# A change to a kernel

A Trainium2 kernel in raw Bass. Each change is traced through the code before it is run; then its result is given, and at the end why.

## The inputs

From the reference program:

~~~python
D_MODEL = 1024
BATCH = 1
SEQ = 256
DEPTH = 1
CONV_CH = 512
CONV_WIDTH = 31
N_HEADS = 8
N_KV_HEADS = 2
HEAD_DIM = 64
WINDOW = 128
ATTN_BLOCK = 128
N_GROUPS = 4
EXPERTS_PER_GROUP = 8
N_EXPERTS = N_GROUPS * EXPERTS_PER_GROUP
EXPERT_TOP_K = 2
D_FF_EXPERT = 512
MOE_BLOCK = 128
NORM_EPS = 1e-6
Q_DIM = N_HEADS * HEAD_DIM
KV_DIM = N_KV_HEADS * HEAD_DIM
IN_COLS = 2 * CONV_CH + Q_DIM + 2 * KV_DIM + 2 * D_MODEL
GRID_W = 64
CTX_LEN = 256
EPS = 1e-6
AXIS_ROPE_DIM = HEAD_DIM // 2
ROPE_THETA = 10000.0
Q_BLOCK = 128
HY_DIM = D_MODEL // 2
HY_ORDER = 2
HY_SHORT = 3
HY_EMB_BANDS = 16
HY_EMB_DIM = 1 + 2 * HY_EMB_BANDS
HY_FFN = 64
HY_FAST_DECAY = 0.3
HY_SLOW_DECAY = 1.5
HY_TARGET = 1e-2
Q_DIM_2 = N_HEADS * HEAD_DIM
KV_DIM_2 = N_KV_HEADS * HEAD_DIM
HY_COLS = (HY_ORDER + 1) * HY_DIM
GATE_COLS = 2 * D_MODEL
IN_COLS_2 = Q_DIM_2 + 2 * KV_DIM_2 + HY_COLS + GATE_COLS
PEER_HEADS = 8
PEER_N_KEYS = 128
PEER_N_EXPERTS = PEER_N_KEYS * PEER_N_KEYS
PEER_DK = 256
def setup_inputs(seed=0):
    out = dict(first_inputs(seed))
    for name, value in second_inputs(seed + 1).items():
        if name != "x":
            out[name + "_2"] = value
    return out
def setup_inputs(seed=0):
    import zlib
    import numpy as np
    out = dict(_drawn_inputs(seed))
    spreads = {}
    factors = {'g_mix': 2.696,
     'ln_conv_b': 3.033,
     'sinks': 3.08,
     'b_group': 4.952,
     'b_expert': 3.096,
     'norm_mix_g_2': 5.067,
     'norm_ffn_g_2': 23.96,
     'q_norm_g_2': 23.706,
     'k_norm_g_2': 27.862,
     'hy_conv_b_2': 4.854,
     'hf_b1_2': 5.451,
     'hf_b2_2': 5.047,
     'hf_b3_2': 3.728,
     'hf_freq_2': 8.0,
     'final_norm_g_2': 7.849,
     'b_dw': 3.029,
     'ln_conv_g': 4.182}
    for name, (base, spread) in spreads.items():
        noise = np.random.default_rng([zlib.crc32(name.encode()), seed]).standard_normal(out[name].shape)
        drawn = base * np.exp(spread * noise) if base else spread * noise
        out[name] = __import__('jax').numpy.asarray(drawn.astype(out[name].dtype))
    for name, factor in factors.items():
        out[name] = (out[name] * factor).astype(out[name].dtype)
    return out
~~~

## The kernel

This version passes the check below. Parts that the changes do not touch are left out, as marked.

~~~python
from contextlib import ExitStack
import collections
import itertools
import numpy as np
import concourse.bass as bass
from concourse import mybir
P = 128
F32 = mybir.dt.float32
I32 = mybir.dt.int32
U32 = mybir.dt.uint32
ALU = mybir.AluOpType
ACT = mybir.ActivationFunctionType
AX = mybir.AxisListType
T = 256
NT = T // P
D = 1024
KD = D // P
# ... lines 18 to 34 left out
GROUP = 32
# ... lines 36 to 41 left out
def shape_constants():
# ... lines 43 to 52 left out
    cs = np.stack([np.cos(ang), np.sin(ang)])
    low = cs[:, :, 0:P]
    c["c_dft"] = low.reshape(2, P, NT, P).transpose(1, 0, 2, 3).astype(np.float32).copy()
    c["c_idft"] = (low / T).reshape(2, P, NT, P).transpose(3, 2, 0, 1).reshape(P, 2 * NT, P).astype(np.float32).copy()
    row, col = np.arange(T) // 64, np.arange(T) % 64
# ... lines 58 to 74 left out
def build(nc, A, out):
    ctx = ExitStack()
    with ctx:
        def sb(name, shape, dt=F32):
# ... lines 79 to 84 left out
        scratch = sb("scratch", [P, NT, D])
        tok2 = sb("tok2", [P, NT, D])
        actT = sb("actT", [P, KD, T])
# ... lines 88 to 98 left out
        before = sb("before", [P, P])
# ... lines 100 to 129 left out
        mtmp = {"a": arena1[:, 0:1024].rearrange("p (b c) -> p b c", b=2)}
        normjunk = arena1[:, 0:2 * D].rearrange("p (a d) -> p a d", d=D)
        qjunk = qT[:, :, :].rearrange("p c t -> p (c t)").unsqueeze(1).to_broadcast([P, NT, D])
        mergedT = tok2[:, :, :].rearrange("p a (c t) -> p (a c) t", t=T)
        filt = spec[:, :, :, :, :].rearrange("p o m a c -> p a (o m) c")
        decay = tok2[:, :, :].rearrange("p a (m c) -> p a m c", m=2)
        fsmall = arena2[0:64, 0:2048].rearrange("p (a t) -> p a t", t=T)
        feat = arena2[0:33, 2048:2304]
        w1s = arena2[0:33, 2304:2368]
        w23 = arena2[0:64, 2368:2496].rearrange("p (a n) -> p a n", a=2)
        fcopy = arena2[64:128, 4 * T:5 * T]
        absb = arena2[:, 0:2048].rearrange("p (g c) -> p g c", c=CH)
        ctxr = arena2[:, 2048:4096].rearrange("p (a d) -> p a d", d=D)
        mrow = attnT[:, :, :].rearrange("p c t -> p (c t)").rearrange("p (b n) -> p b n", n=512)
        ctxw = arena1[:, 2176:4224].rearrange("p (k n) -> p k n", k=KD)
        grow = arena1[:, 1024:1536]
        sg1 = arena1[:, 2176:4224].rearrange("p (i c) -> p i c", c=512)
        kvt = qT[:, :, :].rearrange("p c t -> p (c t)")
        kflat = kdup[:, :, :].rearrange("p a t -> p (a t)")
        prm = kflat[:, 0:384].rearrange("p (a t) -> p a t", t=P)
        prmD = kflat[0:4, 384:448]
        crow = kflat[0:16, 512:640]
        zeros = kdup[:, 0, T:2 * T]
        rt = arena2[:, 0:1024]
        yrow = tok2[0:BOTH, 0, :]
        xT = arena1[:, 0:KD * BOTH].rearrange("p (k c) -> p k c", k=KD)
        hidT = arena1[:, 1024:1024 + 4 * BOTH].rearrange("p (k c) -> p k c", k=4)
        silu = arena1[0:BOTH, 1536:2048]
        hrow = arena1[0:BOTH, 2048:2560]
        pairx = arena2[:, 1280:1536].rearrange("p (t c) -> p t c", t=NT)
        pairw = arena2[:, 1536:1792].rearrange("p (t c) -> p t c", t=NT)
        wtmp = arena2[:, 1024:1280].rearrange("p (t c) -> p t c", t=NT)
        pairT = arena2[:, 1792:2048]
        xcols = scratch[:, :, :].rearrange("p t (k q) -> p t k q", k=KD)
        xperm = scratch[:, :, :].rearrange("p t (k q) -> p t q k", k=KD)
        hcols = hrow.rearrange("p (k q) -> p k q", k=4)
        hperm = hrow.rearrange("p (k q) -> p q k", k=4)
        xgain = sb("xgain", [P, KD])
        MIX_BANK = {(0, 0): 3, (0, 1): 4, (1, 0): 7, (1, 1): 2}
        zs = arena1[:, 0:3072].rearrange("p (c t) -> p c t", t=T)
        y1T, hyoT = zs[:, 4:8, :], zs[:, 8:12, :]
        hpad = arena1[:, 3072:3072 + 4 * (T + 2)].rearrange("p (b c t) -> p b c t", b=2, c=2)
        qtok = arena2[:, 0:1024].rearrange("p (a c) -> p a c", a=NT)
        ktok = arena2[:, 1024:1280].rearrange("p (a c) -> p a c", a=NT)
        sq = arena2[:, 1280:2304].rearrange("p (a c) -> p a c", a=NT)
        rtmp = arena2[:, 2304:3328].rearrange("p (a c) -> p a c", a=NT)
        prob_rooms = [arena2[:, 0:1024], arena2[:, 1024:2048], arena2[:, 2048:3072], arena2[:, 3072:4096],
                      arena1[:, 3072:4096], arena2[:, 1024:2048], arena2[:, 2048:3072], arena2[:, 3072:4096]]
        prob2 = [room[:, 512 * r:512 * (r + 1)] for room in prob_rooms for r in range(2)]
        pT2 = scratch[:, :, :].rearrange("p a (u c) -> p (a u) c", c=512)
        half_dft = dft[:, :, :, :].rearrange("p a t c -> p (a t c)")[:, 0:512].rearrange("p (a t c) -> p a t c", a=2, t=NT)
        siderow = idft[:, :, :].rearrange("p a t -> p (a t)")[:, 512:1024]
        half_idft = idft[:, :, :].rearrange("p a t -> p (a t)")[:, 0:512].rearrange("p (k t) -> p k t", t=P)
        vtime = arena2[:, 0:1024].rearrange("p (a c) -> p a c", a=NT)
        Usb = ring[:, 5, 0:2048].rearrange("p (k c) -> p k c", c=CH)
        Y = ring[:, 5, 2048:4096].rearrange("p (k c) -> p k c", c=CH)
        prod = scratch[:, 1, :]
        g1row = spec[:, 1, :, :, :].rearrange("p a b c -> p (a b c)")[:, 1024:2048]
        keyraw = arena1[:, 0:2048].rearrange("p (a h d) -> p a h d", a=2, d=P)
        gbias = scratch[0:1, :, :].rearrange("p a (b n) -> p (a b) n", n=512)
        gfrow = attnT[:, :, :].rearrange("p c t -> p (c t)")
        pqT = arena2[:, :].rearrange("p (c t) -> p c t", t=T)
        keysT = spec[:, 0, :, :, :].rearrange("p a b c -> p (a b c)").rearrange("p (c n) -> p c n", n=P)
        cand = spec[:, 1, :, :, :].rearrange("p a b c -> p (a b c)")
        S = arena1[:, 0:4096].rearrange("p (t c n) -> p t c n", t=NT, n=P)
        qflat = qT[:, :, :].rearrange("p c t -> p (c t)")
        aflat = attnT[:, :, :].rearrange("p c t -> p (c t)")
        top_v = qflat[:, 0:512].rearrange("p (t c k) -> p t c k", t=NT, k=PTOP)
        top_i = qflat[:, 512:1024].bitcast(U32).rearrange("p (t c k) -> p t c k", t=NT, k=PTOP)
        top_f = kflat[:, 0:512].rearrange("p (t c k) -> p t c k", t=NT, k=PTOP)
        best = kflat[:, 512:768].rearrange("p (t h k) -> p t h k", t=NT, k=PTOP)
        where = kflat[:, 768:1024].bitcast(U32).rearrange("p (t n) -> p t n", t=NT)
        wi = rel[:, 0:64].bitcast(U32).rearrange("p (t n) -> p t n", t=NT)
        wf = rel[:, 64:128].rearrange("p (t n) -> p t n", t=NT)
        dots = aflat[:, 0:256].rearrange("p (t n) -> p t n", t=NT)
        gates = aflat[:, 256:512].rearrange("p (t n) -> p t n", t=NT)
        rowid = aflat[:, 512:768].bitcast(I32).rearrange("p (t n) -> p t n", t=NT)
        rowf = aflat[:, 768:1024].rearrange("p (t n) -> p t n", t=NT)
        rowbufs = [dft[:, :, :, :].rearrange("p a t c -> p (a t c)"), idft[:, :, :].rearrange("p a t -> p (a t)")]
        rowbufs += [ring[:, 0, r * D:(r + 1) * D] for r in range(4)] + [ring[:, 4, r * D:(r + 1) * D] for r in range(4)]
# ... lines 210 to 216 stand in the diff
        diag = arena2[:, :].rearrange("p (i c) -> p i c", c=P)
        row_of, last_use, uses = [], {}, collections.Counter()
        for n in range(len(TURNS) * GROUP):
            b = ROW_ORDER[n] if n < len(ROW_ORDER) else min(last_use, key=last_use.get)
            uses[b] += 1
            row_of.append((b, uses[b], last_use.get(b)))
            last_use[b] = n
        def row_place(table, j, i):
            b, use, before_ = row_of[TURNS.index((table, j)) * GROUP + i]
            return b, use
        def awaited(n):
            m = n - (6 if n < 64 else 10)
            return None if m < 0 else row_place(*TURNS[m // GROUP], m % GROUP)
        def on_vector(j, i):
            return i % 2 == 1 and (j == LAST - 1 or (j == LAST and i < GROUP - 4))
        picks_on = {eng: list(itertools.accumulate([0] + [int(on_vector(j, i) == (eng == "vector")) for j in range(LAST + 1) for i in range(GROUP)]))
                    for eng in ("vector", "tensor")}
        def sums_to(j, i):
            return picks_on["tensor"][GROUP * j + i + 1]
        def adds_to(j, i):
            return picks_on["vector"][GROUP * j + i + 1]
        def row_reader(n):
            table, j = TURNS[n // GROUP]
            i = n % GROUP
            if table == "u":
                return "dotted", GROUP * j + i + 1
            if on_vector(j, i):
                return "added", adds_to(j, i)
            return "summed", sums_to(j, i)
        gate_rows = nc.dram_tensor("gate_rows", (1, 2 * D), F32, kind="Internal").ap()
        bank_full = [sem(f"bank_full{b}") for b in range(8)]
        bank_read = [sem(f"bank_read{b}") for b in range(8)]
        piece_in = [sem(f"piece_in{s}") for s in range(SLOTS)]
        piece2_in = [sem(f"piece2_in{s}") for s in range(SLOTS)]
        prm_in = sem("prm_in")
        const_in = sem("const_in")
        ctx_in = sem("ctx_in")
        dec_in = sem("dec_in")
        act_step = sem("act_step")
        dve_step = sem("dve_step")
        pe_step = sem("pe_step")
        events = {}
        def ev(name):
            if name not in events:
                events[name] = sem(name)
            return events[name]
        def kpiece(w, c0, n=512):
            return w[:, c0:c0 + n].rearrange("(k p) n -> p k n", p=P)
        w_in, w_in2, ada = A["w_in"][0], A["w_in_2"][0], A["ada_w_2"][0]
        ada_groups = ((0, 1, 2, 3), (6, 7, 8, 9), (4, 5, 10, 11))
        GATE_ROWS = 2
        g0 = 3 * CH + 2 * KV * HD
        ada_of = [[(f"ada{j}", kpiece(ada, 512 * j)) for j in js] for js in ada_groups]
        pieces = [("wa", kpiece(w_in, 0)), ("wg", kpiece(w_in, CH)), ("wq", kpiece(w_in, 2 * CH)),
                  ("wkv", kpiece(w_in, 3 * CH, 2 * KV * HD)), ("filt4", A["hf_w4_2"][0]),
                  ("g00", kpiece(w_in, g0)), ("g01", kpiece(w_in, g0 + 512))]
        pieces += ada_of[0] + [("o0", A["w_conv_out"][0].rearrange("(k p) n -> p k n", p=P))] + ada_of[1]
        pieces += [("g10", kpiece(w_in, g0 + D)), ("g11", kpiece(w_in, g0 + D + 512))]
        pieces += ada_of[2]
        pieces += [("o1", A["w_attn_out"][0].rearrange("(k p) n -> p k n", p=P)),
                   ("wo0", kpiece(A["w_out"][0], 0)), ("wo1", kpiece(A["w_out"][0], 512))]
        order1 = (0, 1, 2, 3, 4, 5, 0, 1, 2, 3, 4, 5, 0, 1, 2, 3, 4, 5, 0, 1, 2, 3, 4, 5, 0)
        place1 = {n: (order1[i], order1[:i + 1].count(order1[i])) for i, (n, _) in enumerate(pieces)}
        base_use = [order1.count(s) for s in range(SLOTS)]
        h0 = CH + 2 * KV * HD
        g2 = h0 + 3 * CH
        pieces2 = [("q", kpiece(w_in2, 0), 0), ("kv", kpiece(w_in2, CH, 2 * KV * HD), 1),
                   ("hy0", kpiece(w_in2, h0), 2), ("hy1", kpiece(w_in2, h0 + CH), 3), ("hy2", kpiece(w_in2, h0 + 2 * CH), 4),
                   ("g00", kpiece(w_in2, g2), 0), ("g01", kpiece(w_in2, g2 + 512), 1),
                   ("g10", kpiece(w_in2, g2 + D), 2), ("g11", kpiece(w_in2, g2 + D + 512), 3),
                   ("o0", A["w_attn_out_2"][0].rearrange("(k p) n -> p k n", p=P), 4),
                   ("o1", A["w_hy_out_2"][0].rearrange("(k p) n -> p k n", p=P), 0),
                   ("wo0", kpiece(A["w_out_2"][0], 0), 1), ("wo1", kpiece(A["w_out_2"][0], 512), 2),
                   ("pq0", kpiece(A["peer_wq_2"][0], 0), 3), ("pq1", kpiece(A["peer_wq_2"][0], 512), 5),
                   ("pq3", kpiece(A["peer_wq_2"][0], 1536), 1), ("pq2", kpiece(A["peer_wq_2"][0], 1024), 2)]
        place2 = {n: (slot, [m for m, _, o in pieces2 if o == slot].index(n) + 1) for n, _, slot in pieces2}
        prm_rows, r = [], 0
        for nm in ("g_mix", "b_dw", "ln_conv_g", "ln_conv_b", "norm_mix_g_2", "norm_ffn_g_2", "g_ffn", "hy_conv_w_2", "hy_conv_b_2", "hy_skip_2"):
            flat = A[nm][0].rearrange("j (r c) -> (j r) c", c=P) if nm in ("hy_conv_w_2", "hy_skip_2") else A[nm][0].rearrange("(r c) -> r c", c=P)
            prm_rows.append((prm[r:r + flat.shape[0], 0, :], flat))
# ... lines 297 to 325 left out
        def full(eng, name):
            b, n = groups[name]
            eng.wait_ge(bank_full[b], n)
            return psum[:, b, :]
# ... lines 330 to 334 left out
        def _(pe):
# ... lines 336 to 403 left out
            proj_T("wa", pview(place1, "wa"), actT, KD, 2)
# ... lines 405 to 414 left out
            proj_T("wg", pview(place1, "wg"), actT, KD, 2)
            sine_layer(1)
            proj_T("wa", pview(place1, "wa"), actT, KD, 4, 2)
            sine_layer(2)
            proj_T("wg", pview(place1, "wg"), actT, KD, 4, 2)
            landed(place1, "wq")
            proj_T("wq", pview(place1, "wq"), actT, KD, 4)
# ... lines 422 to 424 left out
            for k in range(KD):
                last = mm(psum[:, b, 0:T], w[:, k, 0:P], actT[:, k, :], k, KD)
            last.then_inc(bank_full[b], 1)
            b = bank("v1")
            for t in range(NT):
                for k in range(KD):
                    last = mm(psum[:, b, t * P:(t + 1) * P], actT[:, k, t * P:(t + 1) * P], w[:, k, P:2 * P], k, KD)
# ... lines 432 to 435 left out
            for m in range(4):
                for t in range(NT):
                    b = bank(f"h{t}{m}")
                    rows = slice(64 * t, 64 * t + 64)
# ... lines 440 to 442 left out
            def gate_unit(pl, tag, br, i):
# ... lines 444 to 446 left out
                for c in range(2):
                    m = (2 * (i % 2) + c) * P
                    for k in range(KD):
                        last = mm(psum[:, b, c * T:(c + 1) * T], wg[:, k, m:m + P], actT[:, k, :], k, KD)
# ... lines 451 to 520 left out
            def score(b, col, h, t, k0, k1):
                r = slice((h % 2) * HD, (h % 2) * HD + HD)
# ... lines 523 to 542 left out
            def pv1(p):
# ... lines 544 to 547 left out
                for cols, at, kc, k, n in ((slice(0, P), 0, 0, 0, 1), (slice(P, T), 1, 0, 0, 2), (slice(P, T), 2, 1, 1, 2)):
# ... lines 549 to 567 left out
            def out_unit_rows(pl, tag, t, n):
# ... lines 569 to 571 left out
                for k in range(KD):
                    last = mm(psum[:, b, :], mergedT[:, k, t * P:(t + 1) * P], w[:, k, :], k, KD)
# ... lines 574 to 585 left out
            def route(t, b):
                halves_out("rn", t)
                for k in range(KD):
                    last = mm(psum[:, b, t * 64:t * 64 + 36], actT[:, k, t * P:(t + 1) * P], wroute[:, k, :], k, KD)
# ... lines 590 to 607 left out
            for t in range(NT):
                halves_out("cx", t)
                b = bank(f"ckv{t}", (2, 3, 4, 5, 6, 7))
                for k in range(KD):
                    last = mm(psum[:, b, 0:256], actT[:, k, t * P:(t + 1) * P], w[:, k, :], k, KD)
# ... lines 613 to 635 left out
            with pe.Fori(0, n_iter) as i:
# ... lines 637 to 639 left out
                both(3, xT, 0, slice(0, FF), KD, "gate_full")
                landed_both(2, i)
                pe.wait_ge(ev("mixed"), 4 * i + 2)
                both(4, xT, 2, slice(0, FF), KD, "up_full")
# ... lines 644 to 660 left out
                for n in range(2):
                    both(5 + n, hidT, 4, slice(n * 512, (n + 1) * 512), 4, f"down_full{n}")
# ... lines 663 to 682 left out
            for t in range(NT):
                halves_out("zn", t)
                b = bank(f"q{t}")
                for k in range(KD):
                    last = mm(psum[:, b, :], actT[:, k, t * P:(t + 1) * P], w[:, k, :], k, KD)
# ... lines 688 to 690 left out
            for t in range(NT):
                b = bank(f"kv{t}")
                for k in range(KD):
                    last = mm(psum[:, b, 0:256], actT[:, k, t * P:(t + 1) * P], w[:, k, :], k, KD)
                last.then_inc(bank_full[b], 1)
            everyday.append(tuple(range(8)))
            for j in range(3):
                landed(place2, f"hy{j}")
                proj_T(f"hy{j}", pview(place2, f"hy{j}"), actT, KD, 4)
            def gate_unit2(br, i, among=None):
# ... lines 701 to 703 left out
                for c in range(2):
                    m = (2 * (i % 2) + c) * P
                    for k in range(KD):
                        last = mm(psum[:, b, c * T:(c + 1) * T], w[:, k, m:m + P], actT[:, k, :], k, KD)
# ... lines 708 to 788 left out
                b = groups[f"bo{br}{t}{u}"][0]
                for c in chunks:
                    m = (4 * u + c) * P
                    for k in range(KC):
                        last = mm(psum[:, b, c * P:(c + 1) * P], wo[:, k, m:m + P], (attnT, hyoT)[br][:, k, t * P:(t + 1) * P], k, KC)
                if chunks[-1] == 3:
                    last.then_inc(bank_full[b], 1)
            emptied(pe, "qT0")
            emptied(pe, "qT1")
            pe.wait_ge(ev("proj_ready"), 3)
            score2(0)
            gate_unit2(1, 3, (4, 5, 6, 7))
            score2(1)
            landed(place2, "o1")
            pe.wait_ge(ev("hy_ready"), 1)
            mixed_half(1, 0, 0, (6,))
            mixed_half(1, 0, 1, (7,))
            for i in range(4):
                score2(i + 2)
                pt2(i)
                if i:
                    pv2(i - 1)
            pv2(3)
            score2(6)
            landed(place2, "o0")
            emptied(pe, "pw0")
            mixed_half(0, 0, 0, (6,))
            mixed_half(0, 0, 1, (7,))
            score2(7)
            everyday.append((5, 4))
            pe.wait_ge(ev("bmerged"), 1)
            out_unit_rows(place2, "b", 0, 0)
            out_unit_rows(place2, "b", 0, 1)
            mixed_half(1, 1, 0, (6,))
            pe.wait_ge(ev("keys_in"), 32)
            kp = arena1[:, 0:2048].rearrange("p (c d) -> p c d", d=P)
            for g in range(4):
                b = bank(f"keyT{g}", (3, 0, 1, 2))
                for c in range(4):
                    last = nc.tensor.transpose(psum[:, b, c * P:(c + 1) * P], kp[:, 4 * g + c, :], ident[:, :])
                last.then_inc(bank_full[b], 1)
            half_T("pn", scratch, "pn_ready", 0)
            mixed_half(1, 1, 1, (7,))
            everyday.append((2, 3, 4, 5, 6, 7))
            def tokens_back(t):
                halves_out("pn", t)
                for n in range(2):
                    b = bank(f"xp{t}{n}", (2 * t + n,))
                    for c in range(4):
                        last = nc.tensor.transpose(psum[:, b, c * P:(c + 1) * P], actT[:, 4 * n + c, t * P:(t + 1) * P], ident[:, :])
                    last.then_inc(bank_full[b], 1)
            def queries(j, t, name="", chunks=(0, 1, 2, 3)):
                landed(place2, f"pq{j}")
                w = pview(place2, f"pq{j}")
                b = bank(f"pq{j}{t}{name}")
                for i, c in enumerate(chunks):
                    for k in range(KD):
                        last = mm(psum[:, b, i * P:(i + 1) * P], w[:, k, c * P:(c + 1) * P], actT[:, k, t * P:(t + 1) * P], k, KD)
                last.then_inc(bank_full[b], 1)
            def key_scores(t, g, name="", rows=(0, 1, 2, 3), need=("",)):
                for nm in need:
                    emptied(pe, f"pq{g}{t}{nm}")
                b = bank(f"ks{t}{g}{name}")
                for n, i in enumerate(rows):
                    h, half = (4 * g + i) // 2, (4 * g + i) % 2
                    last = mm(psum[:, b, n * P:(n + 1) * P], pqT[:, 2 * h + half, t * P:(t + 1) * P],
                              keysT[:, half * 8 + h, :], 0, 1)
                last.then_inc(bank_full[b], 1)
            halves_out("pn", 0)
            queries(0, 0, "a", (0, 1))
            tokens_back(0)
            for g in range(4):
                emptied(pe, f"keyT{g}")
            key_scores(0, 0, "a", (0, 1), ("a",))
            pt2(4)
            queries(0, 0, "b", (2, 3))
            pv2(4)
            pt2(5)
            key_scores(0, 0, "b", (2, 3), ("b",))
            pv2(5)
# ... lines 869 to 878 stand in the diff
            out_unit_rows(place2, "b", 1, 0)
            out_unit_rows(place2, "b", 1, 1)
            half_T("pn", scratch, "pn_ready", 1)
            everyday.append((4, 5, 6, 7))
            halves_out("pn", 1)
            queries(0, 1)
            tokens_back(1)
            queries(1, 1)
            for j in (2, 3):
                queries(j, 0)
                queries(j, 1)
                key_scores(0, j)
            for g in range(4):
                key_scores(1, g)
            def sum_rows(j):
                t = j // 4
                if j % 4 == 0:
                    for n in range(2):
                        bank(f"acc{t}{n}", (4 + 2 * t + n,))
                for i in range(GROUP):
                    if on_vector(j, i):
                        continue
                    b, use = row_place("v", j, i)
                    pe.wait_ge(ev(f"row_in{b}"), 16 * use)
                    pe.wait_ge(ev("diag_ready"), sums_to(j, i))
                    first = j % 4 == 0 and i == 0
                    final = j % 4 == 3 and i == GROUP - 1
                    for n in range(2):
                        last = nc.tensor.matmul(psum[:, 4 + 2 * t + n, :], diag[:, i, :], rowbufs[b][:, n * 512:(n + 1) * 512],
                                                start=first, stop=final)
                    last.then_inc(ev("summed"), 1)
            for j in range(LAST + 1):
                sum_rows(j)
        @block.sync
        def _(sp):
            for t in range(NT):
                sp.dma_start(resid[:, t, :], A["x"][0, t * P:(t + 1) * P, :]).then_inc(ev(f"x_in{t}"), 16)
            sp.dma_start(view(0, pieces[0][1]), pieces[0][1]).then_inc(piece_in[0], 16)
            sp.dma_start(w1s, A["hf_w1_2"][0]).then_inc(ev("filt_in"), 16)
            sp.dma_start(feat, A["c_feat"]).then_inc(ev("filt_in"), 16)
            sp.dma_start(w23[:, 0, :], A["hf_w2_2"][0]).then_inc(ev("filt_in"), 16)
            sp.dma_start(w23[:, 1, :], A["hf_w3_2"][0]).then_inc(ev("filt_in"), 16)
            sp.dma_start(view(1, pieces[1][1]), pieces[1][1]).then_inc(piece_in[1], 16)
            last_reader = {**{f"ada{j}": f"mr{p}" for p, js in enumerate(ada_groups) for j in js}, "filt4": "h13", "wa": "wa1", "wg": "wg1",
                           "wq": "wq1", "wkv": "v1", "o0": "ao03", "g00": "ag01", "g01": "ag03", "o1": "ao13",
                           "g10": "ag11", "g11": "ag13", "wo0": "ax10", "wo1": "ax11"}
            def filled(name):
                b, n = groups[name]
                sp.wait_ge(bank_full[b], n)
            for i, (nm, src) in enumerate(pieces):
                if i < 2:
                    continue
                s = i % SLOTS
                if i >= SLOTS:
                    filled(last_reader[pieces[i - SLOTS][0]])
                dst = ring[0:64, s, 0:2048] if nm == "filt4" else view(s, src)
                sp.dma_start(dst, src).then_inc(piece_in[s], 16)
                if nm == "filt4":
                    sp.dma_start(ring[64:128, s, 0:2048], src).then_inc(ev("filt4_in"), 16)
                    for dstt, cn in ((before, "c_before"), (rel, "c_rel"), (iota, "c_iota")):
                        sp.dma_start(dstt[:, :], A[cn]).then_inc(ev("tables_in"), 16)
                    sp.dma_start(tok2[:, :, :], A["c_decay"].rearrange("p a m c -> p a (m c)")).then_inc(dec_in, 16)
                if nm == "wkv":
                    filled("xn11")
                    for a, c0 in ((0, 2 * D), (1, 5 * D)):
                        sp.dma_start(scratch[0:1, a, :], A["ada_b_2"][:, c0:c0 + D]).then_inc(ev("gbias_in"), 16)
                if nm == "wq":
                    sp.dma_start(half_dft, A["c_dft"]).then_inc(ev("tables_in"), 16)
                    sp.dma_start(half_idft, A["c_idft"]).then_inc(ev("tables_in"), 16)
                    sp.dma_start(rope[:, :, :, :], A["c_rope"]).then_inc(ev("tables_in"), 16)
                if nm == "wo0":
                    filled("pt7")
                    sp.dma_start(ctxr, A["ctx_2"][0].rearrange("(t p) d -> p t d", p=P)).then_inc(ctx_in, 16)
            def expert_piece(s, e):
                h, j = s % 2, s // 2
                w = (A["w_gate"], A["w_up"], A["w_down"])[j][0]
                src = w[e, :, :] if isinstance(e, int) else w[bass.ds(e, 1), :, :].rearrange("e k n -> (e k) n")
                k = 4 if j == 2 else KD
                sp.dma_start(ring[:, s, :].rearrange("p (k n) -> p k n", k=k),
                             src.rearrange("(p k) n -> p k n", p=P)).then_inc(piece_in[s], 16)
# ... lines 959 to 1001 left out
            for t in range(NT):
                for n in range(2):
                    half = slice(n * 512, (n + 1) * 512)
# ... lines 1005 to 1008 left out
        def _(pool):
# ... lines 1010 to 1021 left out
            for turn, (table, j) in enumerate(TURNS):
                tab = A["peer_u_2" if table == "u" else "peer_v_2"][0]
                for i in range(GROUP):
                    b, use, before_ = row_of[turn * GROUP + i]
# ... lines 1026 to 1032 left out
                    landed_row = awaited(turn * GROUP + i)
                    if landed_row:
                        pool.wait_ge(ev(f"row_in{landed_row[0]}"), 16 * landed_row[1])
                    k = GROUP * (j % 4) + i
# ... lines 1037 to 1040 left out
        def _(act):
# ... lines 1042 to 1047 left out
            def last(ins, name):
                b, n = groups[name]
                ins.then_inc(bank_read[b], 1)
                act.wait_ge(bank_read[b], n)
# ... lines 1052 to 1059 left out
            def half_out(name, t, scale, bias=None):
                ps = full(act, f"{name}{t}0")
                for c in range(4):
                    kw = {} if bias is None else {"bias": bias[:, c:c + 1]}
                    ins = nc.scalar.activation(actT[:, c, t * P:(t + 1) * P], ps[:, c * P:(c + 1) * P], ACT.Identity, scale=scale[:, c:c + 1], **kw)
# ... lines 1065 to 1101 left out
            def gate_out(br, i):
                dst = mergedT[:, 2 * i:2 * i + 2, :].rearrange("p c t -> p (c t)") if br == 0 else sg1[:, i, :]
# ... lines 1104 to 1173 left out
            for t in range(NT):
                for n in range(2):
                    ps = full(act, f"cx{t}{n}")
                    for c in range(4):
                        k = 4 * n + c
                        ins = nc.scalar.activation(actT[:, k, t * P:(t + 1) * P], ps[:, c * P:(c + 1) * P], ACT.Identity,
# ... lines 1180 to 1241 left out
            def gate_out2(i):
                copy_out(f"bg0{i}", pair(mergedT, i), func=ACT.Sigmoid)
# ... lines 1244 to 1252 left out
            for i in (1, 2, 0, 3):
                copy_out(f"bg1{i}", pair(actT, i), func=ACT.Sigmoid)
# ... lines 1255 to 1274 left out
            def pick_slice(j):
                return slice(GROUP * (j % 4), GROUP * (j % 4 + 1))
# ... lines 1277 to 1284 left out
            def diagonals(j):
                act.wait_ge(ev("weights_ready"), j + 1)
                for i in range(GROUP):
# ... lines 1288 to 1291 left out
                    k = GROUP * (j % 4) + i
# ... lines 1293 to 1305 left out
            copy_out("pw1", attnT[:, :, P:T])
# ... lines 1307 to 1323 left out
            def final_square(t):
                a(nc.scalar.activation(stat("warm", 1), epscol[:, 0:1], ACT.Sqrt))
                for n in range(2):
                    act.wait_ge(ev("x3_ready"), 2 * t + n + 1)
                    half = slice(n * 512, (n + 1) * 512)
# ... lines 1329 to 1343 left out
        def _(dve):
            counts = {}
            V = nc.vector
            def v(ins, name=None):
                s = ev(name) if name else dve_step
                counts[s.name] = counts.get(s.name, 0) + 1
                ins.then_inc(s, 1)
                dve.wait_ge(s, counts[s.name])
# ... lines 1352 to 1357 left out
            def last(ins, name):
                b, n = groups[name]
                ins.then_inc(bank_read[b], 1)
                dve.wait_ge(bank_read[b], n)
# ... lines 1362 to 1370 left out
            def half_out(name, t, scale, bias=None):
                ps = full(dve, f"{name}{t}1")
                for c in range(4):
                    k = 4 + c
                    o, i = actT[:, k, t * P:(t + 1) * P], ps[:, c * P:(c + 1) * P]
# ... lines 1376 to 1410 left out
            def conv_half(hf):
                cs = slice(2 * hf, 2 * hf + 2)
                emptied(dve, f"wa{hf}")
                emptied(dve, f"wg{hf}")
                v(V.tensor_tensor(vpad[:, cs, 30:30 + T], aT[:, cs, :], sgT[:, cs, :], ALU.mult))
# ... lines 1416 to 1479 left out
            for i in range(4):
                emptied(dve, f"ag0{i}")
                m = mergedT[:, 2 * i:2 * i + 2, :].rearrange("p c t -> p (c t)")
# ... lines 1483 to 1515 left out
            for i in range(4):
                emptied(dve, f"ag1{i}")
                m = mergedT[:, 2 * i:2 * i + 2, :].rearrange("p c t -> p (c t)")
# ... lines 1519 to 1751 left out
            def unit_max(i):
                us = slice(2 * i, 2 * i + 2)
# ... lines 1754 to 1758 left out
            def unit_norm(i):
                us = slice(2 * i, 2 * i + 2)
# ... lines 1761 to 1799 left out
            def merge_half(br, t, u, add=False):
                cs, ts = slice(4 * u, 4 * u + 4), slice(t * P, (t + 1) * P)
                gate = (mergedT, actT)[br][:, cs, ts]
                ps = full(dve, f"bo{br}{t}{u}").rearrange("p (c t) -> p c t", c=4)
                last(V.tensor_tensor(gate, gate, ps, ALU.mult), f"bo{br}{t}{u}")
                if add:
                    v(V.tensor_tensor(mergedT[:, cs, ts], mergedT[:, cs, ts], actT[:, cs, ts], ALU.add), "bmerged" if u else None)
# ... lines 1807 to 1815 left out
            merge_half(1, 0, 0)
            for i in range(4):
                unit_norm(i)
                if i == 0:
                    merge_half(1, 0, 1)
# ... lines 1821 to 1823 left out
            merge_half(0, 0, 0, True)
            merge_half(0, 0, 1, True)
# ... lines 1826 to 1842 left out
            merge_half(1, 1, 0)
            half_out("pn", 0, modsc[:, 2, :], mod[:, 24:32, 0])
            merge_half(1, 1, 1)
# ... lines 1846 to 1868 left out
            def rows_of_table(t, heads):
                n = len(heads) * PTOP
                ns = slice(heads[0] * PTOP, heads[0] * PTOP + n)
                lists = slice(2 * heads[0], 2 * heads[0] + 2 * len(heads))
# ... lines 1873 to 1884 left out
                    oh4 = hot[half].rearrange("p (h k a) -> p h k a", h=len(heads), k=PTOP)
                    v_pair(V.tensor_tensor(oh4, oh4, rep_(tf, 2, [P, len(heads), PTOP, PTOP]), ALU.mult))
                for half, op, arg in halves:
                    v_pair(V.tensor_reduce(wf[:, half, 0:n], hot[half].rearrange("p (n a) -> p n a", a=PTOP), AX.X, ALU.add))
                v_done()
                v(V.scalar_tensor_tensor(rowf[:, t, ns], wf[:, 0, 0:n], float(PKEYS), wf[:, 1, 0:n], ALU.mult, ALU.add))
                v(V.tensor_copy(rowid[:, t, ns], rowf[:, t, ns]), "rowid_ready")
            def pick_slice(j):
                return slice(GROUP * (j % 4), GROUP * (j % 4 + 1))
            def gates_of(j):
                return gates[:, j // 4, pick_slice(j)].rearrange("p (h k) -> p h k", k=PTOP)
            def picks_of(j):
                t, g = j // 4, j % 4
                best_of(t, (2 * g, 2 * g + 1), f"{g}")
                rows_of_table(t, (2 * g, 2 * g + 1))
                shift_of(j)
            def shift_of(j):
                t, g = j // 4, j % 4
                b3 = best[:, t, 2 * g:2 * g + 2, :]
                v(V.tensor_tensor(gates_of(j), b3, b3[:, :, 0:1].to_broadcast([P, 2, PTOP]), ALU.subtract), "best_shift")
            def dots_of(j, picks=range(GROUP), junk=2):
                t = j // 4
                x = psum[:, 2 * t:2 * t + 2, :].rearrange("p b c -> p (b c)")
                if j % 4 == 0 and picks[0] == 0:
                    for n in range(2):
                        full(dve, f"xp{t}{n}")
                for i in picks:
                    b, use = row_place("u", j, i)
                    k = GROUP * (j % 4) + i
                    dve.wait_ge(ev(f"row_in{b}"), 16 * use)
                    V.tensor_tensor_reduce(dotjunk[:, i % junk, :], rowbufs[b], x, 1.0, 0.0, ALU.mult, ALU.add,
                                           dots[:, t, k:k + 1]).then_inc(ev("dotted"), 1)
                    if i or junk == 1:
                        dve.wait_ge(ev("dotted"), GROUP * j + i + 2 - junk)
                dve.wait_ge(ev("dotted"), GROUP * j + picks[-1] + 1)
                if picks[-1] < GROUP - 1:
                    return
                v(V.tensor_copy(stat("dummy", 1), epscol[:, 0:1]), "dots_ready")
            def weigh(j):
                g3 = gates_of(j)
                dve.wait_ge(ev("best_exp"), j + 1)
                v(V.tensor_reduce(stat("gsum"), g3, AX.X, ALU.add))
                v(V.reciprocal(stat("gsum"), stat("gsum")))
                v(V.tensor_tensor(g3, g3, rep_(stat("gsum"), 2, [P, 2, PTOP]), ALU.mult))
                dve.wait_ge(ev("gelu_done"), j + 1)
                g = gates[:, j // 4, pick_slice(j)]
                v(V.tensor_tensor(g, g, dots[:, j // 4, pick_slice(j)], ALU.mult), "weights_ready")
            def add_rows(j):
                acc = scratch[:, 0, :]
                for i in range(GROUP):
                    if not on_vector(j, i):
                        continue
                    b, use = row_place("v", j, i)
                    k = GROUP * (j % 4) + i
                    w = gates[:, j // 4, k:k + 1]
                    dve.wait_ge(ev(f"row_in{b}"), 16 * use)
                    if j == LAST - 1 and i == 1:
                        V.tensor_scalar(acc, rowbufs[b], w, None, ALU.mult).then_inc(ev("added"), 1)
                    else:
                        V.scalar_tensor_tensor(acc, rowbufs[b], w, acc, ALU.mult, ALU.add).then_inc(ev("added"), 1)
                    dve.wait_ge(ev("added"), adds_to(j, i))
            def into_residual(t):
                dve.wait_ge(ev("g2_in"), 32)
                o, r = scratch[:, 0, :], resid[:, t, :]
                if t == 1:
                    v(V.tensor_tensor(o, o, g2row, ALU.mult))
                    v(V.tensor_tensor(r, r, o, ALU.add))
                dve.wait_ge(ev("summed"), sums_to(4 * t + 3, GROUP - 1))
                for n in range(2):
                    half = slice(n * 512, (n + 1) * 512)
                    v(V.tensor_tensor(o[:, half], g2row[:, half], psum[:, 4 + 2 * t + n, :], ALU.mult))
                    v(V.tensor_tensor(r[:, half], r[:, half], o[:, half], ALU.add), "x3_ready")
            def final_norm(t):
                dve.wait_ge(ev("ff_sd"), t + 1)
                v(V.reciprocal(stat("ff_r")[:, t:t + 1], stat("ff_sd")[:, t:t + 1]))
                for n in range(2):
                    r = resid[:, t, n * 512:(n + 1) * 512]
                    v(V.scalar_tensor_tensor(r, r, stat("ff_r")[:, t:t + 1], flrow[:, n * 512:(n + 1) * 512], ALU.mult, ALU.mult), "final_ready")
            best_of(0, (0,), "0a")
            rows_of_table(0, (0,))
# ... lines 1965 to 1981 stand in the diff
                dots_of(j)
                if j == 5:
                    into_residual(0)
                if j == 7:
                    final_norm(0)
                weigh(j)
                if j + 2 <= LAST:
                    picks_of(j + 2)
            add_rows(LAST - 1)
            add_rows(LAST)
            into_residual(1)
            final_norm(1)
_INS = ['x', 'g_mix', 'w_in', 'w_dw', 'b_dw', 'ln_conv_g', 'ln_conv_b', 'sinks', 'w_conv_out', 'w_attn_out', 'w_out', 'g_ffn',
        'w_group', 'b_group', 'w_expert', 'b_expert', 'w_gate', 'w_up', 'w_down', 'g_final', 'c_2', 'ctx_2', 'c_ctx_2',
        'ada_w_2', 'ada_b_2', 'norm_mix_g_2', 'norm_ffn_g_2', 'w_in_2', 'q_norm_g_2', 'k_norm_g_2', 'hy_conv_w_2',
        'hy_conv_b_2', 'hf_w1_2', 'hf_b1_2', 'hf_w2_2', 'hf_b2_2', 'hf_w3_2', 'hf_b3_2', 'hf_w4_2', 'hf_freq_2', 'hy_skip_2',
        'w_attn_out_2', 'w_hy_out_2', 'w_out_2', 'peer_wq_2', 'peer_keys1_2', 'peer_keys2_2', 'peer_u_2', 'peer_v_2',
        'final_norm_g_2']
def kernel(**inputs):
    import numpy as _np
    import concourse.bacc as _bacc
    from concourse import mybir as _mybir
    from concourse.bass_utils import run_bass_kernel_spmd as _run
    nc = _bacc.Bacc("TRN2", target_bir_lowering=False, num_devices=1)
    arrays, aps = {}, {}
    named = {n: _np.ascontiguousarray(inputs[n]) for n in _INS}
    named.update(shape_constants())
    for name, a in named.items():
        arrays[f"in_{name}_dram"] = a
        aps[name] = nc.dram_tensor(f"in_{name}_dram", a.shape, _mybir.dt.from_np(a.dtype), kind="ExternalInput").ap()
    out = nc.dram_tensor("out_0_dram", (1, T, D), F32, kind="ExternalOutput").ap()
    build(nc, aps, out)
    r = _run(nc, [arrays], core_ids=[0])
    return r.results[0]["out_0_dram"]
~~~

## The check

Each version is built for the chip and then run in the instruction-level simulator with its race detector on. The run must end, and the outputs must be finite and agree with the reference within bounds. A version can fail by a data race, a semaphore race, a deadlock, NaN or inf, wrong values, a read of memory that it has not written, or a refusal by the build. The simulator fills memory that was never written with NaN and refuses most reads of bytes that still belong to an earlier tile. The race detector takes semaphore waits and drains, with what follows from them, as order. Queue order serves between TensorE's matmuls and transposes, except in the row-tile case below; on another engine it does not order a compute instruction's write after an earlier compute instruction's read, whatever the distance. It also counts as data races, when nothing orders them, two engines on one PSUM bank and 32-partition quadrant, reads included; two matmuls from different row tiles of one tiling mode into one bank and quadrant; and two Pool instructions in which different Q7 cores both read or both write the same 16 partitions, the cores being counted from each operand's start partition. A wait on an engine's compute instruction covers its earlier compute instructions. Most reads of SBUF or PSUM bytes last written under another tensor's name are refused, padding included.

## Change 1, to the kernel above

~~~diff
--- before.py
+++ after.py
@@ -210,7 +210,7 @@
         rowbufs += [tok2[:, 0, :], tok2[:, 1, :]]
         rowbufs += [ring[:, s_, r * D:(r + 1) * D] for s_ in (3, 5, 2, 1) for r in range(4)]
         assert len(rowbufs) == ROWBUFS
-        ROW_ORDER = [*range(10), *range(4), 10, 11, *range(4, 8), *range(12, 20), *range(8, 12), *range(0, 6), *range(20, 24), *range(6, 10), *range(12, 16), *range(24, 28)]
+        ROW_ORDER = [*range(10), *range(7), 10, 11, *range(7, 10), *range(12, 20), *range(7), 10, 11, *range(7, 10), *range(20, 24), *range(12, 16), *range(24, 28)]
         g2row, flrow = arena1[:, 0:1024], arena1[:, 1024:2048]
         finaljunk = actT[:, :, :].rearrange("p c t -> p (c t)").rearrange("p (a d) -> p a d", d=D)
         dotjunk = scratch
@@ -869,10 +869,10 @@
             for i in (6, 7):
                 pt2(i)
                 pv2(i)
-            queries(1, 0, "a", (0, 1))
             emptied(pe, "pw1")
             mixed_half(0, 1, 0)
             mixed_half(0, 1, 1)
+            queries(1, 0, "a", (0, 1))
             queries(1, 0, "b", (2, 3))
             key_scores(0, 1, need=("a", "b"))
             pe.wait_ge(ev("bmerged"), 2)
@@ -1965,17 +1965,19 @@
             best_of(0, (1,), "0b")
             rows_of_table(0, (1,))
             shift_of(0)
-            for u in range(2):
-                cs = slice(4 * u, 4 * u + 4)
-                last(V.tensor_tensor(mergedT[:, cs, P:T], mergedT[:, cs, P:T], full(dve, f"bo01{u}").rearrange("p (c t) -> p c t", c=4), ALU.mult), f"bo01{u}")
-                v(V.tensor_tensor(mergedT[:, cs, P:T], mergedT[:, cs, P:T], actT[:, cs, P:T], ALU.add), "bmerged" if u else None)
-            dots_of(0, range(0, 8), 1)
+            full(dve, "pw1")
+            dots_of(0, range(0, 3), 1)
+            merge_half(0, 1, 0, True)
+            merge_half(0, 1, 1, True)
+            dots_of(0, range(3, 7), 1)
             picks_of(1)
             mix_in(1, 0)
             mix_in(1, 1)
+            dots_of(0, range(7, 9), 1)
             pn_rows(1)
+            dots_of(0, range(9, 11), 1)
             half_out("pn", 1, modsc[:, 2, :], mod[:, 24:32, 0])
-            dots_of(0, range(8, GROUP))
+            dots_of(0, range(11, GROUP))
             weigh(0)
             picks_of(2)
             for j in range(1, LAST + 1):
~~~

### Trace

1. The hunks in order.
 - `ROW_ORDER`: the same buffer numbers 0..27 in another order, changing the `row_of` triples, the counts on `row_in{b}` and the choices made after the list ends.
 - PE: `queries(1, 0, "a", (0, 1))` moves from before `emptied(pe, "pw1")` to after `mixed_half(0, 1, 1)`. This touches the bank picks for `pq10a`, `bo010` and `bo011`.
 - DVE: `full(dve, "pw1")` is added, and the inline merge loop becomes two `merge_half(0, 1, u, True)` calls.
 - DVE: the dots of j=0 are split into 0-2, 3-6, 7-8, 9-10 (junk 1) and 11-31 (junk 2). `dotted`, `dots`, `scratch` and PSUM banks 0-1 are touched.

2. `ROW_ORDER` length. Old: 10+4+2+4+8+4+6+4+4+4+4 = 54. New: 10+7+2+3+8+7+2+3+4+4+4 = 54. The new placement is:
 - n=0..9: buffers 0..9
 - 10..16: 0..6
 - 17,18: 10,11
 - 19..21: 7..9
 - 22..29: 12..19
 - 30..36: 0..6
 - 37,38: 10,11
 - 39..41: 7..9
 - 42..45: 20..23
 - 46..49: 12..15
 - 50..53: 24..27

 All 28 buffers appear, so `min(last_use, ...)` from n=54 has the full set. It picks 16..19 (last used 26..29), then 0..6. First uses still come in the order 0-9, 10, 11, 12-19, 20-23, 24-27. The Pool's waits for first uses are in left-out lines; a wait keyed on a buffer number would meet the buffers in the same sequence as before.

3. Can `awaited` meet a later increment on a reused buffer? For n<64, m = n-6. The shortest reuse distance in the list is 10 (buffer 0: n=0 then 10); buffer 7 goes 7 to 19 and buffer 10 goes 17 to 37. After n=54 the least recently used of 28 is taken, and the window is at most 10. Row m's buffer is therefore not refilled before the wait on m, and `16 * use` names one DMA only. This closes by the arithmetic.

4. Can the DVE wait for a row the Pool cannot issue?
 - Picks 0-2 use buffers 0, 1, 2: dft, idft and the first quarter of ring slot 0. Slot 0 held `o1`, whose last reader is `mixed_half(1, 1, 1, (7,))`, earlier on PE.
 - Picks 3-6 come after both merges. Buffer 6 is in ring slot 4, which held `o0`, last read by `mixed_half(0, 1, 1)`. The merge of `bo011` already needed that group filled.
 - Picks 7, 8 use buffers 7, 8 at use 1. Picks 9, 10 use buffer 9 at use 1 and buffer 0 at use 2; n=10 needs `dotted` at 1, which pick 0 gives.
 - Picks 11-16 need `dotted` 2..7.

5. The tok2 rows, n=17,18. `mergedT` is tok2, and `out_unit_rows(place2, "b", 1, ...)` reads it after `bmerged` reaches 2. The second `bmerged` comes from `merge_half(0, 1, 1, True)`, after picks 0-2 only. Picks 17 and 18 fall in the last call, after `mix_in(1, *)` has consumed the output groups. No pick before that needs buffer 10 or 11. n=19..21 need `dotted` 8, 9, 10, which picks 7-9 supply.

6. n=22..29 lie in slots 3 and 5, holding pq0 and pq1. PE finishes `queries(0, 1)` and `queries(1, 1)` after `halves_out("pn", 1)`, which needs the DVE's `half_out("pn", 1, ...)`. That call precedes `range(11, GROUP)`, so there is no cycle. n=30,31 reuse buffers 0 and 1 and need `dotted` 11 and 12. n=42 (pq2) and n=50 (pq3) are outside turn 0 and are not needed for `weigh(0)`.

7. Do the early dots overwrite something still read in `scratch`? `pT2` is also scratch, read by `pv2`. The old merges waited on `bo01`, later on PE. The new order has `full(dve, "pw1")`, a wait on the bank count of the group holding the t=1 attention output; PE calls `pv2(7)` last before that group is drained. A wait on an engine's compute instruction covers its earlier compute instructions, and the Trainium skill states that matmuls complete in program order. With `pw1` completed by the final `pv2`, every pT2 read is over. The increment itself is in left-out lines, but `emptied(pe, "pw1")` directly after the pv2 loop agrees with this.

8. `dots` lies in `attnT`. `dots` is `aflat[:, 0:256]`; at t=0 it covers flat columns 0..127, which are `attnT[:, 0, 0:128]`. `mixed_half(0, 1, ...)` reads `attnT[:, k, 128:256]`: flat 128-255, 384-511, 640-767, 896-1023. ACT's `pw1` copy writes the same halves. Picks 0-2 write flat 0..2, so the overlap is empty. The t=0 halves were read by `mixed_half(0, 0, *)`, whose groups the DVE awaited in `merge_half(0, 0, ...)`. gates, rowid and rowf at t=0 begin at 256, 512 and 768, also in t=0 halves.

9. Junk writes. With junk 1 every pick writes `scratch[:, 0, :]` and waits for `i + 2 - 1` = i+1, its own completion. At i=0, `junk == 1` makes the wait happen. Picks 9 and 10 now fall between `pn_rows(1)` and `half_out`, while PE may transpose t=1 of scratch; they write t=0 only. Pick 11 is the first to write `scratch[:, 1, :]`. Before it, `half_out("pn", 1, ...)` waited for `pn11`. If `half_T` issues the halves in the order 0, 1 (left out), that covers both transposes. The old code first wrote the t=1 junk (pick 9) at the same place.

10. Split bookkeeping in `dots_of`. The `full` waits on `xp00` and `xp01` run only when `picks[0] == 0`, the first DVE call, and later calls follow in program order. Only the call ending at 31 emits `dots_ready`, so that count stays one per j. The first pick of a later call is i=3, 7, 9 or 11, and the previous call ended waiting on `picks[-1] + 1`. Banks 0 and 1 are outside the everyday set (2..7) at that point, so the longer span of the dots meets no other group there.

11. `merge_half(0, 1, u, True)`: cs is 4u..4u+3, ts is P:T, gate is `mergedT[:, cs, ts]`, ps is `bo01{u}`, then the add of `actT[:, cs, ts]` with `"bmerged" if u`. These are the removed instructions exactly, so `bmerged` still reaches 2.

12. The PE move. Does anything wait for `pq10a` before `pw1` is emptied? If ACT's program drained `pq10a` before `copy_out("pw1", attnT[:, :, P:T])`, PE would wait on `pw1` while ACT waited on `pq10a`. The lines around that copy are left out. PE fills `pw1` before `pq10a` in both versions, so draining in fill order gives `pw1` first; an inverse order is not shown. `key_scores(0, 1, need=("a", "b"))` still follows both queries. The drained queries go into `pqT` later than before, which cannot hasten an overwrite of the arena2 probabilities.

13. Bank picks shift because `bo010` and `bo011` are claimed before `pq10a`; `bank` itself is left out. Their possible predecessors are key scores, transposes and queries. `ks00b` belongs to `best_of(0, (1,), "0b")`, ahead of the dots. `bo01*` is read after pick 2, and pick 2 depends on no later PE work. A cycle through bank reuse is not found.

14. Forecast: the version is expected to pass. The riskiest new access is pick 0's write to `scratch[:, 0, :]` while attention may still read pT2, closed by `full(dve, "pw1")`. The remaining doubt is a possible deadlock through the left-out ACT order of `pw1` and `pq10a`; no printed line shows one.

Verdict before the run: it passes the check (chance of passing: 83 in 100).

### Result

The version passed the check. It also gave the right result on a Trainium2 chip.

## Why change 1 passed

A near version failed with a data race:

~~~text
RaceCondition: Single-core race (core 0)
WRITE(scratch) without proper synchronization with prior op READ(scratch) which is PE instruction #2491, but this WRITE is only synchronized with PE instructions through #2474.
Prior Instruction I-1866 :  PE Matmult wait:S[bank_read4]>=28 out=[dt.float32@psum_set+3840:[[4096, 64], [1, 128]]] in=[dt.float32@scratch_set:[[2048, 128], [1, 128]], dt.float32@vtok_set+64:[[512, 128], [1, 64]]] start_tensor_calc=True stop_tensor_calc=False tile_size=(128, 64) tile_position=(0, 0) 
[cut]
~~~

From that version to this one:

~~~diff
--- before.py
+++ after.py
@@ -1966,4 +1966,5 @@
             rows_of_table(0, (1,))
             shift_of(0)
+            full(dve, "pw1")
             dots_of(0, range(0, 3), 1)
             merge_half(0, 1, 0, True)
~~~

The risky place is the first call, `dots_of(0, range(0, 3), 1)`. Each pick there writes its products to `dotjunk[:, i % junk, :]`, which is `scratch[:, 0, :]`, and `pT2` is a view of the same `scratch`. PE's attention matmuls `pv2` read it, the last being `pv2(7)`, directly before `emptied(pe, "pw1")`.

The added `full(dve, "pw1")` holds the DVE until that group's bank is counted full, so the reads of `scratch` are over before the first dot product is written. The removed loop had the same protection by another route: it waited on `full(dve, f"bo01{u}")`, and PE issues those groups after `emptied(pe, "pw1")`.

The near version lacks only that line. Its message names a WRITE of `scratch` against a READ by PE instruction #2491, a matmul with operands in `scratch_set` and `vtok_set`, while the write is synchronised with PE only through #2474. The write is likely pick 0's product; the message's writer is cut.

The rule comes from the check and the message: a write needs a semaphore wait that covers the earlier read on another engine. `pw1` is such a wait, since a wait on an engine's compute instruction covers its earlier compute instructions.

The trace in hindsight. The forecast was right. Step 7 decided it: it found `pT2` in `scratch` and closed it with `full(dve, "pw1")`, the line whose absence gives the near version's race.

Step 3 recounts correctly: buffers 0 to 6 come back after 10 rows, 7 to 9 after 12 (7 to 19) and then 20, 10 and 11 after 20 (17 to 37), and 12 to 15 after 24, so 10 is the shortest distance in the list. 

Steps 2, 7, 9, 12 and 13 rested partly on left-out lines: the Pool's waits, the fill of `pw1`, `half_T`, ACT's order and `bank`. The pass settles the deadlock doubt of steps 12 and 13 for this program.

To carry over. When DVE work that writes a shared scratch buffer is moved ahead of a wait on a later PE group, check that some remaining wait covers the last PE read of that buffer under its other view.
